# A change to a kernel

A Trainium2 kernel in raw Bass. Each change is traced through the code before it is run; then its result is given, and at the end why.

## The inputs

From the reference program:

~~~python
D_MODEL = 1024
BATCH = 1
SEQ = 512
DEPTH = 1
DEC_BATCH = 8
DEC_SEQ = 1
PAST_LEN = 2048
PAGE_SIZE = 128
F32 = jnp.float32
EPS = 1e-6
N_META = 16
N_BRANCH = 4
BRANCH_W = D_MODEL // N_BRANCH
HA = 4
DVA = BRANCH_W // HA
DQA = DVA // 2
QBLK = 128
HB = 4
DKB = BRANCH_W // HB
DVB = BRANCH_W // HB
RET_CHUNK = 128
ROPE_BASE = 10000.0
WC = BRANCH_W
HC = 4
BWC = WC // HC
CONV_W = 4
LRU_C = 8.0
HD = 4
DVD = BRANCH_W // HD
DKD = DVD // 2
GLA_RANK = 16
GLA_TAU = 16.0
GLA_CHUNK = 16
N_GROUPS = 4
EXP_PER_GROUP = 4
N_EXPERTS = N_GROUPS * EXP_PER_GROUP
TOP_K_IN = 2
D_EXPERT = 256
SPLITS = (HA * 2 * DQA, HA * 2 * DQA, HA * DVA,
          HB * DKB, HB * DKB, HB * DVB, HB * DVB,
          WC, WC,
          HD * DKD, HD * DKD, HD * DVD, HD * DVD, GLA_RANK)
IN_W = sum(SPLITS)
kernel_name = 'hybrid_diffattn_retention_rglru_gla_hmoe_step'
~~~

The reference program's inputs, by name, type and shape:

~~~text
x_prompt: float32 [1, 512, 1024]
x_sample: float32 [8, 1, 1024]
cache_k_a: float32 [1, 160, 128, 4, 64]
cache_v_a: float32 [1, 160, 128, 4, 64]
state_ret: float32 [1, 8, 4, 64, 64]
state_lru_h: float32 [1, 8, 256]
state_lru_conv: float32 [1, 8, 3, 256]
state_gla: float32 [1, 8, 4, 32, 64]
page_table: int32 [8, 16]
meta: float32 [16, 1024]
norm1: float32 [1, 1024]
w_in: float32 [1, 1024, 3088]
qn: float32 [1, 32]
kn: float32 [1, 32]
lam: float32 [1, 4, 32]
an: float32 [1, 64]
rn: float32 [1, 64]
conv_w: float32 [1, 4, 256]
conv_b: float32 [1, 256]
lru_wa: float32 [1, 4, 64, 64]
lru_ba: float32 [1, 256]
lru_wx: float32 [1, 4, 64, 64]
lru_bx: float32 [1, 256]
lru_lam: float32 [1, 256]
gla_w2: float32 [1, 16, 128]
gla_b: float32 [1, 128]
gn: float32 [1, 64]
w_branch: float32 [1, 4, 256, 1024]
w_merge: float32 [1, 1024, 4096]
b_merge: float32 [1, 4096]
w_out: float32 [1, 1024, 1024]
norm2: float32 [1, 1024]
rg_w: float32 [1, 1024, 4]
rg_b: float32 [1, 4]
re_w: float32 [1, 1024, 16]
re_b: float32 [1, 16]
ex_w1: float32 [1, 16, 1024, 256]
ex_w3: float32 [1, 16, 1024, 256]
ex_w2: float32 [1, 16, 256, 1024]
~~~

## The kernel

This version passes the check below. Parts that the changes do not touch are left out, as marked.

~~~python
from contextlib import ExitStack
import concourse.bass as bass
from concourse import mybir
F32 = mybir.dt.float32
I32 = mybir.dt.int32
ALU = mybir.AluOpType
ACT = mybir.ActivationFunctionType
X = mybir.AxisListType.X
P = 128
DM = 1024
KT = DM // P
META, SEQ, DEC = 16, 512, 8
L = META + SEQ
T = L + DEC
HT = T // 2
N = SEQ + DEC
HN = N // 2
NB = 5
TAIL = L - 4 * P
H = 4
PAST, PAGE = 2048, 128
PAGES = PAST // PAGE
HALF = PAGES // 2
SLOTS = PAGES + 1
XT = L + 2 * DEC
NV = 2
GROUPS = 64 // NV
NE = 16
PAIRS = NE // 2
OVER = 8
ROWS = (NE + OVER) * P
RB = N // NB
WCH = 1280
RING = 6
EPS = 1e-6
LAM0 = 0.8 - 0.6
NEG = -1.0e30
C_ID, C_PERM, C_B32, C_B64, C_ONE = 0, 128, 256, 384, 512
C_SEL = 640
C_COS = C_SEL + 159
C_SIN = C_COS + T
C_DT = C_SIN + T
C_MASK = C_DT + H * L
C_DEC = C_MASK + 144
C_GAM = C_DEC + NB * H
C_NEW = C_GAM + 2
C_EPS = C_NEW + 1
C_LT = C_EPS + 1
C_IO = C_LT + P
C_W = C_IO + 16
V_N1, V_N2, V_QN, V_KN, V_AN, V_RN, V_GN = 0, 8, 16, 17, 18, 19, 20
V_CW, V_CB, V_BA, V_BX, V_LL, V_GB, V_BM, V_RB = 22, 30, 32, 34, 36, 38, 39, 71
V_LAM, V_ST = 91, 219
V_WA = V_ST + 64
V_WX = V_WA + 256
V_RW = V_WX + 256
V_DA = V_RW + 160
V_G2 = V_DA + 128
V_W = V_G2 + 128
PROJ = (["AQ0", "AQ1", "AK0", "AK1", "V0", "V1", "V2", "V3", "AMS0", "AMS1", "AMS2", "AMS3",
# ... lines 61 to 67 left out
AT = {name: i for i, name in enumerate(PROJ)}
UNIT0 = AT["BK0"]
CHUNKS = ["AQ0", "AQ1", "AK0", "AK1", "V0", "V1", "V2", "V3", "BQ0", "BQ1", "BK0", "BK1",
          "BG0", "BG1", "CX0", "CX1", "CG0", "CG1", "DQ", "DK", "DV0", "DV1", "DR0", "DR1"]
N_IN = len(CHUNKS)
MERGES = [f"G{n}{m}" for n in "BC" for m in range(KT)] + [f"GD{m}" for m in range(KT)] + [f"GA{m}" for m in range(KT)]
BR = {"A": 0, "B": 2, "C": 4, "D": 6}
CH = CHUNKS + MERGES + ["DP0", "DP1"] + [f"WO{m}" for m in range(KT)]
CAT = {name: i for i, name in enumerate(CH)}
def program(nc, w_in, w_mg, w_dp, w_out, w_13, w_2, x_d, n2_d, xT_d, const_d, vec_d, ret0_d, gla0_d, kc, vc, pt, o):
    with ExitStack() as ctx:
        def sb(name, cols, dt=F32):
            return ctx.enter_context(nc.sbuf_tensor(name, [P, cols], dt))
        def sem(name):
            return ctx.enter_context(nc.semaphore(name))
        def scratch(name, shape):
            return nc.dram_tensor(name, shape, F32, kind="Internal").ap()
# ... lines 85 to 87 left out
        scr_x = scratch("scr_x", (ROWS, DM))
# ... lines 89 to 91 left out
        xn = sb("xn", KT * T)
        ring = sb("ring", RING * WCH)
        sgd = sb("sgd", KT * N)
        qk = sb("qk", 8 * T)
# ... lines 96 to 100 left out
        vtok = sb("vtok", NB * 512)
        br = sb("br", 8 * N)
        kv = sb("kv", SLOTS * 256)
        tmp = sb("tmp", 4288)
        qb = sb("qb", 2144)
# ... lines 106 to 108 left out
        pts = ctx.enter_context(nc.sbuf_tensor("pts", [1, DEC * PAGES], I32))
        itab = ctx.enter_context(nc.sbuf_tensor("itab", [P, 10 + OVER + 1], I32))
        ps = ctx.enter_context(nc.psum_tensor("ps", [P, 8, 512], F32))
        def cc(at, n=1, rows=slice(0, P)):
            return cst[rows, at:at + n]
        def vv(at, n=1, rows=slice(0, P)):
            return vec[rows, at:at + n]
        def view(t, off, *dims):
            n = 1
            for d in dims:
                n *= d
            a = t[:, off:off + n]
            if len(dims) == 1:
                return a
            names = "abcd"[:len(dims)]
            return a.rearrange(f"p ({' '.join(names)}) -> p {' '.join(names)}", **dict(zip(names[1:], dims[1:])))
# ... lines 125 to 157 left out
        S = view(cst, C_DT, DEC, SLOTS, 8)
        W = view(cst, C_DT + 1088, DEC, SLOTS, 4)
# ... lines 160 to 167 left out
        das = sgt[0:16, 0:T]
        hres = [view(tmp, b * DM, DM)[0:RB] for b in range(4)] + [bg[0:RB, 0:DM]]
        tk = [view(xn, b * DM, DM)[0:RB] for b in range(4)] + [cg[0:RB, 0:DM]]
        tT = view(qk, 0, KT, N)
        n2row = dqk[0:RB, 0:DM]
        lg = view(ea, 0, NB, 20)
        rt = view(ea, 100, 20, NB, 4)
        f1, f2, sel, pos = [view(dr, 80 * i, NB, 4, 4) for i in range(4)]
        tot = view(dr, 320, NB, NE)
        ecnt, eov, eend, edel = [view(dr, 400 + 16 * i, NE) for i in range(4)]
        ecmp = view(dr, 464, OVER, NE)
        pos_f, tab_f = view(dr, 600, 10), view(dr, 610, OVER + 1)
        w13b = [view(kv, 0, KT, 512), view(br, 0, KT, 512)]
        w2b = [view(sgd, 0, 2, DM), view(sgd, 2048, 2, DM)]
        xe = [view(ring, DM * i, DM) for i in range(2)]
        xeT = [view(ring, 2 * DM + DM * i, KT, P) for i in range(2)]
        yb = [view(ring, 4 * DM + DM * i, 2, 512) for i in range(2)]
        si = [view(ring, 6 * DM + 256 * i, 256) for i in range(2)]
        hm = [view(ring, 6 * DM + 512 + 256 * i, 256) for i in range(2)]
        hT = [view(cx, 256 * i, 2, P) for i in range(2)]
        y1 = [view(kv, b * DM, DM)[0:RB] for b in range(4)] + [view(xn, 0, DM)[0:RB]]
        y2 = [view(br, b * DM, DM)[0:RB] for b in range(4)] + [view(xn, DM, DM)[0:RB]]
        w_ld = [sem(f"w_ld{i}") for i in range(RING)]
        ld_x, ld_c, ld_v, ld_pt, ld_g0 = sem("ld_x"), sem("ld_c"), sem("ld_v"), sem("ld_pt"), sem("ld_g0")
        ld_rs, ld_q = sem("ld_rs"), sem("ld_q")
        x_sq = sem("x_sq")
        xms, xsd, xn_ok = sem("xms"), sem("xsd"), sem("xn_ok")
        pj, pj_free = sem("pj"), sem("pj_free")
# ... lines 196 to 208 left out
        s_mx, s_mxt, s_mx1, s_mxm, s_sub, s_exp, s_sum, s_tot, s_w = [sem(f"smp{i}") for i in range(9)]
        a_raw, a_osq = sem("a_raw"), sem("a_osq")
        la_z, la_e, la_m, s_dv = sem("la_z"), sem("la_e"), sem("la_m"), sem("s_dv")
        vb_ld = [sem("vb_ld0"), sem("vb_ld1")]
        vb_s0, g_scan, g_st, g_p, g_mm = sem("vb_s0"), sem("g_scan"), sem("g_st"), sem("g_p"), sem("g_mm")
        d_raw, d_sq = sem("d_raw"), sem("d_sq")
        wo, wo_free, ld_x2 = sem("wo"), sem("wo_free"), sem("ld_x2")
        wo_rd = [sem("wo_rd0"), sem("wo_rd1")]
        ld_n2, h_sq, n2_sd, t_ok = sem("ld_n2"), sem("h_sq"), sem("n2_sd"), sem("t_ok")
        tt_t, tt_a, tt_d, lgm = sem("tt_t"), sem("tt_a"), sem("tt_d"), sem("lgm")
        r1, r2, sel_ok, rank_ok, idx_ok = sem("r1"), sem("r2"), sem("sel_ok"), sem("rank_ok"), sem("idx_ok")
        zero_ok, zeroed, xs_ok = sem("zero_ok"), sem("zeroed"), sem("xs_ok")
        m_w13, m_w2 = [sem("m_w13_0"), sem("m_w13_1")], [sem("m_w2_0"), sem("m_w2_1")]
        m_xe, m_yst = [sem("m_xe0"), sem("m_xe1")], [sem("m_yst0"), sem("m_yst1")]
        m_t, m_tev, m_h1, m_si, m_h = sem("m_t"), sem("m_tev"), sem("m_h1"), sem("m_si"), sem("m_h")
        m_ht, m_htev, m_y, m_ya, m_yd = sem("m_ht"), sem("m_htev"), sem("m_y"), sem("m_ya"), sem("m_yd")
        o_go, o_ld, o_t, o_tev, o_h1 = sem("o_go"), sem("o_ld"), sem("o_t"), sem("o_tev"), sem("o_h1")
        o_si, o_h, o_ht, o_htev, o_y, o_ya, o_yd, o_st = [sem(f"o_{k}") for k in ("si", "h", "ht", "htev", "y", "ya", "yd", "st")]
        yg, y_ok = [sem(f"yg{b}") for b in range(NB)], sem("y_ok")
        dch, ach, pch, outs = sem("dch"), sem("ach"), sem("pch"), sem("outs")
        y_out = sem("y_out")
        kv0, ea_ok, rst_out, rs_out = sem("kv0"), sem("ea_ok"), sem("rst_out"), sem("rs_out")
        k_out, par, lam_e, c_st = sem("k_out"), sem("par"), sem("lam_e"), sem("c_st")
        block = ctx.enter_context(nc.Block())
        def on_rows(idx):
            return bass.IndirectOffsetOnAxis(ap=idx, axis=0)
        class Chain:
            def __init__(self, eng, s):
                self.eng, self.s, self.n = eng, s, 0
            def __call__(self, ins):
                self.n += 1
                ins.then_inc(self.s, 1)
                self.eng.wait_ge(self.s, self.n)
        def bank2(pair, w, base=0):
            return ps[:, 2 * pair + base:2 * pair + base + 2, 0:w]
        def fold(a, w):
            return a.rearrange("p (a b) -> p a b", a=2)
        POOL_OUTS = 4
        @block.sync
        def _(sp):
            def reader_done(c):
                name = CH[c]
                if name in MERGES and name[1] != "D":
                    sp.wait_ge(pj, AT["P" + name[1:]] + 1)
                elif name.startswith("DP"):
                    sp.wait_ge(pj, AT[f"PD{4 * int(name[2]) + 3}"] + 1)
                elif name.startswith("WO"):
                    sp.wait_ge(wo_rd[int(name[2])], 1)
                else:
                    sp.wait_ge(pj, AT[name] + 1)
            def chunk(c):
                name = CH[c]
# ... lines 261 to 270 left out
                s = c % RING
                sp.dma_start(ring[:, s * WCH:s * WCH + n], src).then_inc(w_ld[s], 16)
            def cache(j):
                b, half, is_v = j % 16 // 2, j % 2, j // 16
                if j >= 2:
                    i = j - 2
                    sp.wait_ge(*((k_used, i + 1) if i < 16 else (v_used, i - 15)))
                if j == 0:
                    sp.wait_ge(ld_pt, 16)
# ... lines 280 to 292 left out
            def values(j):
                if j >= 2:
                    sp.wait_ge(g_p, j - 1)
                    sp.wait_ge(g_st, j - 1)
                else:
                    sp.wait_ge(s_dv, 16)
                    sp.wait_ge(br_ok, 2)
                for h in range(H):
                    src = scr_dv[h * 64 + j * NV:h * 64 + (j + 1) * NV, :]
                    sp.dma_start(vb[32 * h:32 * h + 32, j % 2, :, :], src.partition_broadcast(32))\
                      .then_inc(vb_ld[j % 2], 16)
# ... lines 304 to 342 left out
            for j in range(2, GROUPS):
                while c < min(CAT["GA0"] + (j - 2) // 4 + 4, len(CH)):
                    chunk(c)
                    c += 1
                values(j)
            while c < len(CH):
                chunk(c)
                c += 1
            sp.wait_ge(g_mm, GROUPS)
            for b in range(NB):
                sp.dma_start(hres[b], x_d[b * RB:(b + 1) * RB, :]).then_inc(ld_x2, 16)
            sp.dma_start(n2row, n2_d.partition_broadcast(RB).rearrange("p a n -> p (a n)")).then_inc(ld_n2, 16)
            sp.wait_ge(br_ok, 4)
            sp.dma_start(w13b[0], w_13[0]).then_inc(m_w13[0], 16)
            sp.wait_ge(pj, len(PROJ))
            sp.dma_start(w13b[1], w_13[1]).then_inc(m_w13[1], 16)
            sp.wait_ge(mg_used, 4 * KT)
            for i in range(2):
                sp.dma_start(w2b[i], w_2[i]).then_inc(m_w2[i], 16)
            sp.wait_ge(xs_ok, 16 * 2 * NB)
            for i in range(2):
                sp.dma_start(xe[i], scr_x[i * P:(i + 1) * P, :]).then_inc(m_xe[i], 16)
            with sp.Fori(1, PAIRS) as q:
                for s in range(2):
                    i = q * 2 + s
                    sp.wait_ge(m_h1, i - 1)
                    sp.dma_start(w13b[s], w_13[bass.ds(i, 1), :, :, :].rearrange("a p k n -> (a p) k n")).then_inc(m_w13[s], 16)
                    sp.wait_ge(m_t, i - 1)
                    sp.dma_start(xe[s], scr_x[bass.ds(i * P, P), :]).then_inc(m_xe[s], 16)
                    sp.wait_ge(m_y, i - 1)
                    sp.dma_start(w2b[s], w_2[bass.ds(i, 1), :, :, :].rearrange("a p k n -> (a p) k n")).then_inc(m_w2[s], 16)
            sp.wait_ge(idx_ok, 1)
            n_over = sp.value_load(itab[0:1, 10 + OVER:11 + OVER], min_val=0, max_val=OVER)
            with sp.If(n_over > 0):
                sp.wait_ge(m_h1, NE)
                sp.wait_ge(m_y, NE)
                sp.wait_ge(m_t, NE)
                with sp.Fori(0, n_over) as i:
                    sp.wait_ge(o_go, i + 1)
                    e = sp.value_load(itab[0:1, bass.ds(i + 10, 1)], min_val=0, max_val=NE - 1)
                    sp.dma_start(w13b[0], w_13[bass.ds(e, 1), :, :, :].rearrange("a p k n -> (a p) k n")).then_inc(o_ld, 16)
                    sp.dma_start(w2b[0], w_2[bass.ds(e, 1), :, :, :].rearrange("a p k n -> (a p) k n")).then_inc(o_ld, 16)
                    sp.dma_start(xe[0], scr_x[bass.ds(i * P + NE * P, P), :]).then_inc(o_ld, 16)
            for b in range(NB):
                sp.wait_ge(y_ok, b + 1)
# ... lines 388 to 390 left out
        def _(pe):
            def loaded(c):
                pe.wait_ge(w_ld[c % RING], 16 * (c // RING + 1))
            def wsl(c, k, n=P):
                s = c % RING * WCH
                return ring[:, s + k * P:s + k * P + n]
            def free(t):
                if t >= 2:
                    pe.wait_ge(pj_free, t - 1)
            def stat(name, lhsT, srcs, hw):
                t = AT[name]
                free(t)
                for h in range(2):
                    for i, s in enumerate(srcs):
                        mm = pe.matmul(ps[:, 2 * (t % 2) + h, 0:hw], lhsT, s[:, h * hw:(h + 1) * hw],
                                       start=(i == 0), stop=(i == len(srcs) - 1))
                mm.then_inc(pj, 1)
            def tiled(name, hw=HT, col0=0):
                t, c = AT[name], CAT[name]
                free(t)
                loaded(c)
                for h in range(2):
                    for k in range(KT):
                        mm = pe.matmul(ps[:, 2 * (t % 2) + h, 0:hw], wsl(c, k),
                                       xnv[:, k, col0 + h * hw:col0 + (h + 1) * hw], start=(k == 0), stop=(k == KT - 1))
                mm.then_inc(pj, 1)
            pe.wait_ge(ld_c, 16)
            for k in range(KT):
# ... lines 419 to 425 left out
            def values_tile(i):
                t, c = AT[f"V{i}"], CAT[f"V{i}"]
                free(t)
                loaded(c)
                for b in range(NB):
                    rows = min(P, T - b * P)
                    for k in range(KT):
                        mm = pe.matmul(ps[0:rows, 2 * (t % 2) + b // 4, (b % 4) * P:(b % 4 + 1) * P],
                                       xnv[:, k, b * P:b * P + rows], wsl(c, k), start=(k == 0), stop=(k == KT - 1))
                mm.then_inc(pj, 1)
            def scores(s):
                h, i = s // 4, s % 4
# ... lines 438 to 451 left out
            def wt_at(b):
                return (6, P * b) if b < 4 else (7, 0)
            def transposes(s):
                i = s % 4
                pe.wait_ge(scomb, s + 1)
                if s >= 1:
                    pe.wait_ge(swt_ev, s)
                if i == 3:
                    pe.wait_ge(sav_ev, s)
                for b in range(i + 2):
                    rows = P if b <= i else META
                    bk, c0 = wt_at(b)
                    mm = pe.transpose(ps[0:rows, bk, c0:c0 + P], prb[:, s % 2, 0, b * P:b * P + rows], ident)
                mm.then_inc(swt, 1)
            def weighted(s):
                h, i = s // 4, s % 4
                pe.wait_ge(swt_ev, s + 1)
                if s >= 1:
                    pe.wait_ge(sav_ev, s)
                if i == 2:
                    pe.wait_ge(sexp, 2 * s + 4)
                for b in range(i + 2):
                    rows = P if b <= i else META
                    mm = pe.matmul(ps[64 * (h % 2):64 * (h % 2) + 64, 7, 384:512], vt[0:rows, b, h * 64:h * 64 + 64],
                                   wtb[0:rows, s % 2, b, :], start=(b == 0), stop=(b == i + 1))
                mm.then_inc(sav, 1)
            def extras(name):
                s = AT[name] - UNIT0
                if s == 0:
                    pe.wait_ge(a_ok, 4)
                if 2 <= s < 18:
                    weighted(s - 2)
                if 1 <= s < 17:
                    transposes(s - 1)
                if 0 <= s < 16:
                    scores(s)
            for name in PROJ[:AT["LA"] + 1]:
# ... lines 489 to 496 left out
                elif name.startswith("AMS"):
                    pe.wait_ge(a_sq, int(name[3]) + 1)
                    stat(name, cc(C_B32, P), [asq[:, int(name[3]), :]], HT)
                elif name.startswith("ROT"):
                    pe.wait_ge(pj_free, AT["BK1"] + 1)
                    stat(name, cc(C_PERM, P), [bqk[:, int(name[3]), :]], HT)
                elif name == "DA":
                    free(t)
                    for h in range(2):
                        for k in range(KT):
                            mm = pe.matmul(ps[0:16, 2 * (t % 2) + h, 0:HT], vv(V_DA + 16 * k, 16),
                                           xnv[:, k, h * HT:(h + 1) * HT], start=(k == 0), stop=(k == KT - 1))
                    mm.then_inc(pj, 1)
                elif name == "LA":
                    free(t)
                    pe.wait_ge(pj_free, AT["DA"] + 1)
                    for h in range(2):
                        mm = pe.matmul(ps[:, 2 * (t % 2) + h, 0:HT], vv(V_G2, P, slice(0, 16)),
                                       das[:, h * HT:(h + 1) * HT], start=True, stop=True)
                    mm.then_inc(pj, 1)
                else:
                    tiled(name)
# ... lines 519 to 527 left out
            def ret_scores(u):
                h, j = units[u]
                rows, t0 = min(P, L - j * P), max(META, j * P)
                r = slice(64 * (h % 2), 64 * (h % 2) + 64)
                if u >= 2:
                    pe.wait_ge(at_w, u - 1)
                pe.matmul(ps[0:rows, 4 + u % 2, 0:L - t0], bqk[r, 2 + h // 2, j * P:j * P + rows],
                          bqk[r, h // 2, t0:L], start=True, stop=True).then_inc(at_s, 1)
            def ret_out(u):
                h, j = units[u]
                rows, t0 = min(P, L - j * P), max(META, j * P)
                pe.wait_ge(at_w, u + 1)
                pe.matmul(ps[64 * (h % 2):64 * (h % 2) + 64, 6 + h // 2, t0 - META:SEQ],
                          vt[0:rows, j, 256 + h * 64:256 + h * 64 + 64], atb[0:rows, u % 2, 0:L - t0],
                          start=(j == 0), stop=(j == NB - 1)).then_inc(at_o, 1)
# ... lines 543 to 579 left out
            def gate_tile(n, m):
                tiled(f"G{n}{m}", HN, META)
            def branch_tile(n, m):
# ... lines 583 to 588 left out
                for h in range(2):
                    for k in range(2):
                        w = (wsl(CAT["DP0"] + m // 4, (m % 4) * 2 + k) if n == "D" else wsl(CAT[f"G{n}{m}"], KT + k))
                        mm = pe.matmul(ps[:, 2 * (t % 2) + h, 0:HN], w,
                                       brv[:, BR[n] + k, h * HN:(h + 1) * HN], start=(k == 0), stop=(k == 1))
                mm.then_inc(pj, 1)
            for i, n in enumerate("BC"):
                for m in range(KT):
# ... lines 597 to 602 left out
            pe.wait_ge(s_mx1, 1)
            pe.matmul(ps[:, 5, 0:64], mxb, cst[0:64, C_ID:C_ID + 64], start=True, stop=True).then_inc(s_mxm, 1)
            gate_tile("D", 0)
            pe.wait_ge(s_sum, 1)
            pe.matmul(ps[:, 5, 64:128], cc(C_ONE, P), sm, start=True, stop=True).then_inc(s_tot, 1)
            gate_tile("D", 1)
            pe.wait_ge(s_w, 1)
            def sample_values(j):
                b, half = j // 2, j % 2
                ns = HALF + half
                pe.wait_ge(kv_ld[half], (128, 144)[half] * (DEC + b + 1))
                for s in range(ns):
                    for t in range(2):
                        mm = pe.matmul(ps[:, 4 + t, 256 + 2 * b:256 + 2 * b + 2], kvb[half][:, s, t * P:(t + 1) * P],
                                       W[:, b, half * HALF + s, 2 * t:2 * t + 2],
                                       start=(half == 0 and s == 0), stop=(half == 1 and s == ns - 1))
                mm.then_inc(v_used, 1)
# ... lines 620 to 630 left out
            def gla(j):
                pe.wait_ge(g_p, j + 1)
                for i in range(NV):
                    v = j * NV + i
                    g, v32 = v // 32, v % 32
                    lhsT = cst[:, C_SEL + 31 - v32:C_SEL + 31 - v32 + P]
                    pe.matmul(ps[:, 6 + g, 0:SEQ], lhsT, pbv[:, j % 2, i, 0:SEQ], start=(v32 == 0), stop=(v32 == 31))
                    mm = pe.matmul(ps[:, 4, g * DEC:(g + 1) * DEC], lhsT, pbv[:, j % 2, i, SEQ + 1:L:2],
                                   start=(v32 == 0), stop=(v32 == 31))
                mm.then_inc(g_mm, 1)
# ... lines 641 to 654 left out
            pe.wait_ge(mg_used, 4 * KT)
            pe.wait_ge(pj_free, len(PROJ))
            for c8 in range(8):
                half, kp = c8 // 4, c8 % 4
# ... lines 659 to 682 left out
            for b in range(NB):
                pe.wait_ge(tt_a, b + 1)
                pe.wait_ge(tt_d, b + 1)
                for k in range(KT):
                    mm = pe.matmul(ps[0:RB, 6, b * 32:b * 32 + 20], tT[:, k, b * RB:(b + 1) * RB],
                                   vv(V_RW + 20 * k, 20), start=(k == 0), stop=(k == KT - 1))
            mm.then_inc(lgm, 1)
            pe.wait_ge(sel_ok, 1)
            selm = sel[0:RB].rearrange("p b g e -> p (b g e)")
            pe.matmul(ps[0:RB, 4, 0:NB * NE], cst[0:RB, C_LT:C_LT + RB], selm, start=True, stop=True)
            pe.matmul(ps[:, 5, 0:NB * NE], cst[0:RB, C_ONE:C_ONE + P], selm, start=True, stop=True).then_inc(rank_ok, 1)
            def rows_T(s):
                for k in range(KT):
                    mm = pe.transpose(ps[:, k // 4, (k % 4) * P:(k % 4 + 1) * P], xe[s][:, k * P:(k + 1) * P], ident)
                return mm
            def hidden(s):
                for k in range(KT):
                    mm = pe.matmul(ps[:, 2 + s, :], xeT[s][:, k, :], w13b[s][:, k, :], start=(k == 0), stop=(k == KT - 1))
                return mm
            def hidden_T(s):
                for f in range(2):
                    mm = pe.transpose(ps[:, 4 + s, f * P:(f + 1) * P], hm[s][:, f * P:(f + 1) * P], ident)
                return mm
            def outputs(s):
                for n in range(2):
                    for f in range(2):
                        mm = pe.matmul(ps[:, 6 + n, :], hT[s][:, f, :], w2b[s][:, f, n * 512:(n + 1) * 512],
                                       start=(f == 0), stop=(f == 1))
                return mm
            def step(q, s, last=False):
                i, o_ = q * 2 + s, 1 - s
                def end_h():
                    pe.wait_ge(m_h, i)
                    hidden_T(o_).then_inc(m_ht, 1)
                def end_y():
                    pe.wait_ge(m_htev, i)
                    pe.wait_ge(m_w2[o_], q * 16 + 16 * s)
                    if not (isinstance(i, int) and i < 2):
                        pe.wait_ge(m_ya, i - 1)
                        pe.wait_ge(m_yd, i - 1)
                    outputs(o_).then_inc(m_y, 1)
                first = isinstance(i, int) and i == 0
                if not first:
                    end_h()
                pe.wait_ge(m_tev, i + 1)
                pe.wait_ge(m_w13[s], q * 16 + 16)
                hidden(s).then_inc(m_h1, 1)
                if not last:
                    pe.wait_ge(m_xe[o_], q * 16 + 16 * s + 16)
                    rows_T(o_).then_inc(m_t, 1)
                if not first:
                    end_y()
            pe.wait_ge(m_xe[0], 16)
            rows_T(0).then_inc(m_t, 1)
            step(0, 0)
            step(0, 1)
            with pe.Fori(1, PAIRS - 1) as q:
                step(q, 0)
                step(q, 1)
            step(PAIRS - 1, 0)
            step(PAIRS - 1, 1, last=True)
            pe.wait_ge(m_h, NE)
            hidden_T(1).then_inc(m_ht, 1)
            pe.wait_ge(m_htev, NE)
            pe.wait_ge(m_w2[1], 16 * PAIRS)
            pe.wait_ge(m_ya, NE - 1)
            pe.wait_ge(m_yd, NE - 1)
            outputs(1).then_inc(m_y, 1)
            pe.wait_ge(idx_ok, 1)
            n_over = pe.value_load(itab[0:1, 10 + OVER:11 + OVER], min_val=0, max_val=OVER)
            with pe.If(n_over > 0):
                pe.wait_ge(m_ya, NE)
                pe.wait_ge(m_yd, NE)
                with pe.Fori(0, n_over) as i:
                    pe.wait_ge(o_ld, i * 48 + 48)
                    rows_T(0).then_inc(o_t, 1)
                    pe.wait_ge(o_tev, i + 1)
                    hidden(0).then_inc(o_h1, 1)
                    pe.wait_ge(o_h, i + 1)
                    hidden_T(0).then_inc(o_ht, 1)
                    pe.wait_ge(o_htev, i + 1)
                    outputs(0).then_inc(o_y, 1)
        @block.scalar
        def _(act):
            link = Chain(act, ach)
            act.dma_start(cst[:, :], const_d).then_inc(ld_c, 16)
            act.dma_start(vec[:, :], vec_d).then_inc(ld_v, 16)
            act.wait_ge(ld_x, 16)
            for k in range(KT):
                if k >= 2:
                    act.wait_ge(xms, k - 1)
                act.activation(view(kv, (k % 2) * T, T), xraw[:, k, :], ACT.Square).then_inc(x_sq, 1)
            act.wait_ge(ld_c, 16)
            act.wait_ge(ld_v, 16)
            eps = cc(C_EPS)
            act.wait_ge(xms, KT)
            act.activation(fold(view(kv, 0, T), HT), bank2(2, HT), ACT.Sqrt, bias=eps, scale=1.0 / DM).then_inc(xsd, 1)
            act.activation(xxs[:, :, :, 0:3], view(vec, V_ST, 2, DEC, 3), ACT.Copy).then_inc(c_st, 1)
            act.wait_ge(par, 1)
# ... lines 782 to 784 left out
            def ready(name):
                act.wait_ge(pj, AT[name] + 1)
                return 2 * (AT[name] % 2)
            def pair(name, w):
                b = ready(name)
                return ps[:, b:b + 2, 0:w]
            def copy(name, dst, w, func=ACT.Copy, **kw):
                act.activation(fold(dst, w), pair(name, w), func, **kw).then_inc(pj_free, 1)
            def spread(name, dst, off=0, scale=1.0, smp=None):
                b = ready(name)
                act.activation(dst[:, off:off + HT], ps[:, b, 0:HT], ACT.Copy, scale=scale)
                act.activation(dst[:, off + HT:off + L], ps[:, b + 1, 0:L - HT], ACT.Copy, scale=scale)
                act.activation(smp, ps[:, b + 1, L - HT:HT], ACT.Copy, scale=scale).then_inc(pj_free, 1)
            def exps(s):
# ... lines 799 to 802 left out
                for m in range(2):
                    act.wait_ge(smx, 2 * s + (2 if i == 3 else m + 1))
                    nb = sc[:, 8 + 2 * (s % 2) + m:9 + 2 * (s % 2) + m]
                    ins = act.activation(prb[:, s % 2, m, 0:min(n, 512)], ps[:, 4 + m, 0:min(n, 512)], ACT.Exp, bias=nb,
# ... lines 807 to 812 left out
            def wt_copy(s):
                i = s % 4
                act.wait_ge(swt, s + 1)
                if s >= 2:
                    act.wait_ge(sav, s - 1)
                act.activation(wtb[:, s % 2, 0:i + 1, :], ps[:, 6, 0:(i + 1) * P].rearrange("p (a b) -> p a b", b=P),
                               ACT.Copy)
                src = ps[0:META, 7, 0:P] if i == 3 else ps[0:META, 6, P * (i + 1):P * (i + 2)]
                act.activation(wtb[0:META, s % 2, i + 1, :], src, ACT.Copy).then_inc(swt_ev, 1)
            for name in PROJ[:AT["LA"] + 1]:
                t = AT[name]
# ... lines 824 to 916 left out
            def merge(n, m, i):
                if i >= 2:
                    act.wait_ge(mg_used, i - 1)
                if i == 0:
                    act.wait_ge(br_ok, 1)
                copy(f"G{n}{m}", sgtv[:, i % 2, :], HN, ACT.Sigmoid, bias=vv(V_BM + 8 * "ABCD".index(n) + m))
                copy(f"P{n}{m}", ptv[:, i % 2, :], HN)
                act.wait_ge(pj_free, AT[f"P{n}{m}"] + 1)
                act.sem_inc(mg, 1)
# ... lines 926 to 962 left out
            for b in range(NB):
                act.wait_ge(wo_free, NB + b + 1)
                if b:
                    act.wait_ge(h_sq, b)
                act.activation(sgt[0:RB, 0:DM], hres[b], ACT.Square, accum_out=sc[0:RB, 40 + b:41 + b]).then_inc(h_sq, 1)
            act.wait_ge(h_sq, NB)
            act.activation(sc[0:RB, 45:50], sc[0:RB, 40:45], ACT.Sqrt, bias=cst[0:RB, C_EPS:C_EPS + 1], scale=1.0 / DM)\
# ... lines 970 to 978 left out
            def rows_copy(s):
                return act.activation(xeT[s].rearrange("p (a k) n -> p a (k n)", a=2), ps[:, 0:2, :], ACT.Copy)
            def silu(s):
                return act.activation(si[s], ps[:, 2 + s, 0:256], ACT.Silu)
            def out_copy(s):
                return act.activation(yb[s][:, 0, :], ps[:, 6, :], ACT.Copy)
            def step(q, s, last=False):
                i, o_ = q * 2 + s, 1 - s
                act.wait_ge(m_h1, i + 1)
                silu(s).then_inc(m_si, 1)
                if not last:
                    act.wait_ge(m_t, i + 2)
                    rows_copy(o_).then_inc(m_tev, 1)
                if isinstance(i, int) and i == 0:
                    return
                act.wait_ge(m_y, i)
                if not (isinstance(i, int) and i < 3):
                    act.wait_ge(m_yst[o_], q * 16 - (16 if s == 0 else 0))
                out_copy(o_).then_inc(m_ya, 1)
            act.wait_ge(m_t, 1)
            rows_copy(0).then_inc(m_tev, 1)
            step(0, 0)
# ... lines 1001 to 1007 left out
            step(PAIRS - 1, 1, last=True)
            act.wait_ge(m_y, NE)
            act.wait_ge(m_yst[1], 16 * (PAIRS - 1))
            out_copy(1).then_inc(m_ya, 1)
            act.wait_ge(idx_ok, 1)
            n_over = act.value_load(itab[0:1, 10 + OVER:11 + OVER], min_val=0, max_val=OVER)
            with act.If(n_over > 0):
                act.wait_ge(m_yst[0], 16 * PAIRS)
                with act.Fori(0, n_over) as i:
                    act.wait_ge(o_t, i + 1)
                    rows_copy(0).then_inc(o_tev, 1)
                    act.wait_ge(o_h1, i + 1)
                    silu(0).then_inc(o_si, 1)
                    act.wait_ge(o_y, i + 1)
                    out_copy(0).then_inc(o_ya, 1)
        @block.vector
        def _(dve):
# ... lines 1025 to 1058 left out
            def causal_max(s):
                i = s % 4
                n = META + P * (i + 1)
                for m in range(2):
# ... lines 1063 to 1067 left out
                    if i < 3:
                        dve.tensor_reduce(nb, main[:, 0:k], X, ALU.max, negate=True).then_inc(smx, 1)
                    else:
                        dve.wait_ge(sco, 2 * s + 2)
# ... lines 1072 to 1088 left out
            def av_copy(s):
                h, i = s // 4, s % 4
                dve.wait_ge(sav, s + 1)
                if s == 0:
                    dve.wait_ge(zeroed, 16 * (NE + 2 * OVER))
                r = slice(64 * (h % 2), 64 * (h % 2) + 64)
                dve.tensor_copy(brv[r, h // 2, P * i:P * (i + 1)], ps[r, 7, 384:512]).then_inc(sav_ev, 1)
            def rotate(i):
                dve.wait_ge(pj_free, AT[f"ROT{i}"] + 1)
                link(tt(rot[:, i % 2, :], rot[:, i % 2, :], cc(C_SIN, T), ALU.mult))
                link(tt(bqk[:, i, :], bqk[:, i, :], cc(C_COS, T), ALU.mult))
                tt(bqk[:, i, :], bqk[:, i, :], rot[:, i % 2, :], ALU.add).then_inc(rot_ok, 1)
# ... lines 1101 to 1207 left out
            def gla(j):
                v = vb[:, j % 2, :, :]
                dve.wait_ge(vb_s0, j + 1)
                link(tt(v, v, kx, ALU.mult))
                vf = v.rearrange("p a t -> p (a t)")
                link(dve.tensor_tensor_scan(vf, ea[:, :], vf, 0.0, ALU.mult, ALU.add))
                dve.sem_inc(g_scan, 1)
                if j >= 2:
                    dve.wait_ge(g_mm, j - 1)
                tt(pbv[:, j % 2, :, :], v[:, :, META:XT], qx, ALU.mult).then_inc(g_p, 1)
            def a_norm():
                for t in range(2):
                    dve.wait_ge(pj_free, AT[f"AOS{t}"] + 1)
                    link(dve.reciprocal(osd[:, t, :], osd[:, t, :]))
                    ins = stt(brv[:, t, :], brv[:, t, :], sc[:, 22:23], osd[:, t, :], ALU.mult, ALU.mult)
                ins.then_inc(br_ok, 1)
# ... lines 1224 to 1244 left out
            for b in range(NB):
                dve.wait_ge(tt_t, b + 1)
                dve.tensor_copy(tT[:, 4:8, b * RB:(b + 1) * RB],
                                ps[:, 2 * (b % 2) + 1, :].rearrange("p (k n) -> p k n", n=P)[:, :, 0:RB]).then_inc(tt_d, 1)
            dve.wait_ge(lgm, 1)
            R = slice(0, RB)
            l_ = lg[R, :, :]
# ... lines 1252 to 1255 left out
            def first_of(oh, eq, c):
                link(dve.tensor_copy(oh[:, :, 0:1], eq[:, :, 0:1]))
                link(dve.tensor_copy(c, eq[:, :, 0:1]))
                for i in range(1, 4):
                    link(tt(oh[:, :, i:i + 1], eq[:, :, i:i + 1], c, ALU.is_gt))
                    link(tt(c, c, eq[:, :, i:i + 1], ALU.max))
# ... lines 1262 to 1324 left out
            def h_mult(s):
                return tt(hm[s], si[s], ps[:, 2 + s, 256:512], ALU.mult)
            def hT_copy(s):
                return dve.tensor_copy(hT[s].rearrange("p f n -> p (f n)"), ps[:, 4 + s, 0:256])
            def out_copy(s):
                return dve.tensor_copy(yb[s][:, 1, :], ps[:, 7, :])
            def step(q, s):
                i, o_ = q * 2 + s, 1 - s
                if not (isinstance(i, int) and i == 0):
                    dve.wait_ge(m_ht, i)
                    hT_copy(o_).then_inc(m_htev, 1)
                dve.wait_ge(m_si, i + 1)
                h_mult(s).then_inc(m_h, 1)
                if isinstance(i, int) and i == 0:
                    return
                dve.wait_ge(m_y, i)
                if not (isinstance(i, int) and i < 3):
                    dve.wait_ge(m_yst[o_], q * 16 - (16 if s == 0 else 0))
                out_copy(o_).then_inc(m_yd, 1)
            step(0, 0)
            step(0, 1)
# ... lines 1346 to 1350 left out
            dve.wait_ge(m_ht, NE)
            hT_copy(1).then_inc(m_htev, 1)
            dve.wait_ge(m_y, NE)
            dve.wait_ge(m_yst[1], 16 * (PAIRS - 1))
            out_copy(1).then_inc(m_yd, 1)
            n_over = dve.value_load(itab[0:1, 10 + OVER:11 + OVER], min_val=0, max_val=OVER)
            with dve.If(n_over > 0):
                dve.wait_ge(m_yst[0], 16 * PAIRS)
                with dve.Fori(0, n_over) as i:
                    dve.wait_ge(o_si, i + 1)
                    h_mult(0).then_inc(o_h, 1)
                    dve.wait_ge(o_ht, i + 1)
                    hT_copy(0).then_inc(o_htev, 1)
                    dve.wait_ge(o_y, i + 1)
                    out_copy(0).then_inc(o_yd, 1)
            for b in range(NB):
# ... lines 1367 to 1370 left out
        def _(pool):
# ... lines 1372 to 1382 left out
            for i in range(NE + OVER):
                pool.dma_start(scr_x[i * P:(i + 1) * P, :], zero).then_inc(zeroed, 16)
            for i in range(NE, NE + OVER):
                pool.dma_start(scr_y[i * P:(i + 1) * P, :], zero).then_inc(zeroed, 16)
# ... lines 1387 to 1401 left out
            def merge(i, n, m):
                pool.wait_ge(mg, i + 1)
                p_ = ptv[:, i % 2, :]
                g = sgv[:, m, :] if n == "D" else sgtv[:, i % 2, :]
                if i < KT:
                    pool.tensor_tensor(acc[:, m, :], g, p_, ALU.mult).then_inc(mg_used, 1)
                else:
                    link(pool.tensor_tensor(p_, g, p_, ALU.mult))
                    pool.tensor_tensor(acc[:, m, :], acc[:, m, :], p_, ALU.add).then_inc(mg_used, 1)
# ... lines 1411 to 1415 left out
            def fill(j):
                pool.wait_ge(vb_ld[j % 2], 64 * (j // 2 + 1))
                pool.tensor_copy(vb[:, j % 2, :, L:XT:2], view(g0, 0, 64, DEC)[:, j * NV:(j + 1) * NV, :]).then_inc(vb_s0, 1)
            def states(j):
                pool.wait_ge(g_scan, j + 1)
                pool.tensor_copy(gst[:, :, j * NV:(j + 1) * NV].rearrange("p n v -> p v n"), vb[:, j % 2, :, L - 1:XT:2])\
                    .then_inc(g_st, 1)
# ... lines 1423 to 1443 left out
            def store(q, s):
                i = q * 2 + s
                pool.wait_ge(m_ya, i + 1)
                pool.wait_ge(m_yd, i + 1)
                dst = scr_y[i * P:(i + 1) * P, :] if isinstance(i, int) else scr_y[bass.ds(i * P, P), :]
                pool.dma_start(dst, yb[s].rearrange("p a n -> p (a n)")).then_inc(m_yst[s], 16)
# ... lines 1450 to 1503 left out
_OUT = {"y": (N, DM), "k": (P, 2, T), "v": (T, 256), "ret_p": (64, H, 64), "ret_s": (P, 2, DEC, 64),
        "c": (P, 2, 36), "gla": (P, 1 + DEC, 64)}
def kernel(**inputs):
# ... lines 1507 to 1510 left out
    def cols(v):
        return np.ascontiguousarray(v.reshape(-1, P).T)
    def tiles(w):
        return w.reshape(KT, P, -1).transpose(1, 0, 2)
# ... lines 1515 to 1528 left out
    w_13 = np.concatenate([a["ex_w1"][0].reshape(NE, KT, P, 256), a["ex_w3"][0].reshape(NE, KT, P, 256)], 3).transpose(0, 2, 1, 3)
    w_2 = a["ex_w2"][0].reshape(NE, 2, P, DM).transpose(0, 2, 1, 3)
# ... lines 1531 to 1534 left out
    v[:, V_QN], v[:, V_KN] = np.tile(a["qn"][0], 4), np.tile(a["kn"][0], 4)
    v[:, V_AN], v[:, V_RN] = np.tile(a["an"][0], 2), np.tile(a["rn"][0], 2)
    v[:, V_GN], v[:, V_GN + 1] = np.tile(a["gn"][0][:32], 4), np.tile(a["gn"][0][32:], 4)
# ... lines 1538 to 1561 left out
    for name, arr in (("w_in", w_in), ("w_mg", w_mg), ("w_dp", w_dp), ("w_out", w_out), ("w_13", w_13), ("w_2", w_2),
# ... lines 1563 to 1567 left out
        args.append(nc.dram_tensor("in_" + name, arr.shape, mybir.dt.from_np(arr.dtype), kind="ExternalInput").ap())
    o = {k: nc.dram_tensor("out_" + k, s, F32, kind="ExternalOutput").ap() for k, s in _OUT.items()}
# ... lines 1570 to 1586 left out
~~~

## The check

Each version is built for the chip and then run in the instruction-level simulator with its race detector on. The run must end, and the outputs must be finite and agree with the reference within bounds. A version can fail by a data race, a semaphore race, a deadlock, NaN or inf, wrong values, a read of memory that it has not written, or a refusal by the build. The simulator fills memory that was never written with NaN and refuses most reads of bytes that still belong to an earlier tile. The race detector takes semaphore waits and drains, with what follows from them, as order. Queue order serves between TensorE's matmuls and transposes, except in the row-tile case below; on another engine it does not order a compute instruction's write after an earlier compute instruction's read, whatever the distance. It also counts as data races, when nothing orders them, two engines on one PSUM bank and 32-partition quadrant, reads included; two matmuls from different row tiles of one tiling mode into one bank and quadrant; and two Pool instructions in which different Q7 cores both read or both write the same 16 partitions, the cores being counted from each operand's start partition. A wait on an engine's compute instruction covers its earlier compute instructions. Most reads of SBUF or PSUM bytes last written under another tensor's name are refused, padding included.

## Change 1, to the kernel above

~~~diff
--- before.py
+++ after.py
@@ -27,6 +27,7 @@
 GROUPS = 64 // NV
 NE = 16
 PAIRS = NE // 2
+DEEP = 4
 OVER = 8
 ROWS = (NE + OVER) * P
 RB = N // NB
@@ -177,8 +178,8 @@
         ecnt, eov, eend, edel = [view(dr, 400 + 16 * i, NE) for i in range(4)]
         ecmp = view(dr, 464, OVER, NE)
         pos_f, tab_f = view(dr, 600, 10), view(dr, 610, OVER + 1)
-        w13b = [view(kv, 0, KT, 512), view(br, 0, KT, 512)]
-        w2b = [view(sgd, 0, 2, DM), view(sgd, 2048, 2, DM)]
+        w13b = [view(t, 0, KT, 512) for t in (kv, br, qk, xn)]
+        w2b = [view(sgd, 0, 2, DM), view(sgd, 2 * DM, 2, DM), view(qb, 0, 2, DM), view(vtok, 0, 2, DM)]
         xe = [view(ring, DM * i, DM) for i in range(2)]
         xeT = [view(ring, 2 * DM + DM * i, KT, P) for i in range(2)]
         yb = [view(ring, 4 * DM + DM * i, 2, 512) for i in range(2)]
@@ -218,7 +219,7 @@
         tt_t, tt_a, tt_d, lgm = sem("tt_t"), sem("tt_a"), sem("tt_d"), sem("lgm")
         r1, r2, sel_ok, rank_ok, idx_ok = sem("r1"), sem("r2"), sem("sel_ok"), sem("rank_ok"), sem("idx_ok")
         zero_ok, zeroed, xs_ok = sem("zero_ok"), sem("zeroed"), sem("xs_ok")
-        m_w13, m_w2 = [sem("m_w13_0"), sem("m_w13_1")], [sem("m_w2_0"), sem("m_w2_1")]
+        m_w = [sem(f"m_w{i}") for i in range(DEEP)]
         m_xe, m_yst = [sem("m_xe0"), sem("m_xe1")], [sem("m_yst0"), sem("m_yst1")]
         m_t, m_tev, m_h1, m_si, m_h = sem("m_t"), sem("m_tev"), sem("m_h1"), sem("m_si"), sem("m_h")
         m_ht, m_htev, m_y, m_ya, m_yd = sem("m_ht"), sem("m_htev"), sem("m_y"), sem("m_ya"), sem("m_yd")
@@ -352,25 +353,33 @@
             for b in range(NB):
                 sp.dma_start(hres[b], x_d[b * RB:(b + 1) * RB, :]).then_inc(ld_x2, 16)
             sp.dma_start(n2row, n2_d.partition_broadcast(RB).rearrange("p a n -> p (a n)")).then_inc(ld_n2, 16)
+            def expert(i, w):
+                w1, w2 = (w_13[i], w_2[i]) if isinstance(i, int) else \
+                    [m[bass.ds(i, 1), :, :, :].rearrange("a p k n -> (a p) k n") for m in (w_13, w_2)]
+                sp.dma_start(w13b[w], w1).then_inc(m_w[w], 16)
+                sp.dma_start(w2b[w], w2).then_inc(m_w[w], 16)
+            def rows(i, s):
+                src = scr_x[i * P:(i + 1) * P, :] if isinstance(i, int) else scr_x[bass.ds(i * P, P), :]
+                sp.dma_start(xe[s], src).then_inc(m_xe[s], 16)
             sp.wait_ge(br_ok, 4)
-            sp.dma_start(w13b[0], w_13[0]).then_inc(m_w13[0], 16)
-            sp.wait_ge(pj, len(PROJ))
-            sp.dma_start(w13b[1], w_13[1]).then_inc(m_w13[1], 16)
             sp.wait_ge(mg_used, 4 * KT)
-            for i in range(2):
-                sp.dma_start(w2b[i], w_2[i]).then_inc(m_w2[i], 16)
+            expert(0, 0)
+            expert(1, 1)
+            sp.wait_ge(lgm, 1)
+            expert(2, 2)
             sp.wait_ge(xs_ok, 16 * 2 * NB)
-            for i in range(2):
-                sp.dma_start(xe[i], scr_x[i * P:(i + 1) * P, :]).then_inc(m_xe[i], 16)
-            with sp.Fori(1, PAIRS) as q:
-                for s in range(2):
-                    i = q * 2 + s
-                    sp.wait_ge(m_h1, i - 1)
-                    sp.dma_start(w13b[s], w_13[bass.ds(i, 1), :, :, :].rearrange("a p k n -> (a p) k n")).then_inc(m_w13[s], 16)
-                    sp.wait_ge(m_t, i - 1)
-                    sp.dma_start(xe[s], scr_x[bass.ds(i * P, P), :]).then_inc(m_xe[s], 16)
-                    sp.wait_ge(m_y, i - 1)
-                    sp.dma_start(w2b[s], w_2[bass.ds(i, 1), :, :, :].rearrange("a p k n -> (a p) k n")).then_inc(m_w2[s], 16)
+            rows(0, 0)
+            rows(1, 1)
+            expert(3, 3)
+            with sp.Fori(1, NE // DEEP) as q:
+                for w in range(DEEP):
+                    sp.wait_ge(m_t, q * DEEP + (w - 3))
+                    rows(q * DEEP + (w - 2), w % 2)
+                    sp.wait_ge(m_y, q * DEEP + (w - DEEP + 1))
+                    expert(q * DEEP + w, w)
+            for i in (NE - 2, NE - 1):
+                sp.wait_ge(m_t, i - 1)
+                rows(i, i % 2)
             sp.wait_ge(idx_ok, 1)
             n_over = sp.value_load(itab[0:1, 10 + OVER:11 + OVER], min_val=0, max_val=OVER)
             with sp.If(n_over > 0):
@@ -695,59 +704,52 @@
                 for k in range(KT):
                     mm = pe.transpose(ps[:, k // 4, (k % 4) * P:(k % 4 + 1) * P], xe[s][:, k * P:(k + 1) * P], ident)
                 return mm
-            def hidden(s):
+            def hidden(s, w):
                 for k in range(KT):
-                    mm = pe.matmul(ps[:, 2 + s, :], xeT[s][:, k, :], w13b[s][:, k, :], start=(k == 0), stop=(k == KT - 1))
+                    mm = pe.matmul(ps[:, 2 + s, :], xeT[s][:, k, :], w13b[w][:, k, :], start=(k == 0), stop=(k == KT - 1))
                 return mm
             def hidden_T(s):
                 for f in range(2):
                     mm = pe.transpose(ps[:, 4 + s, f * P:(f + 1) * P], hm[s][:, f * P:(f + 1) * P], ident)
                 return mm
-            def outputs(s):
+            def outputs(s, w):
                 for n in range(2):
                     for f in range(2):
-                        mm = pe.matmul(ps[:, 6 + n, :], hT[s][:, f, :], w2b[s][:, f, n * 512:(n + 1) * 512],
+                        mm = pe.matmul(ps[:, 6 + n, :], hT[s][:, f, :], w2b[w][:, f, n * 512:(n + 1) * 512],
                                        start=(f == 0), stop=(f == 1))
                 return mm
-            def step(q, s, last=False):
-                i, o_ = q * 2 + s, 1 - s
-                def end_h():
+            def step(q, w):
+                i, s, o_ = q * DEEP + w, w % 2, 1 - w % 2
+                first, last = (isinstance(i, int) and i == n for n in (0, NE - 1))
+                if not first:
                     pe.wait_ge(m_h, i)
                     hidden_T(o_).then_inc(m_ht, 1)
-                def end_y():
-                    pe.wait_ge(m_htev, i)
-                    pe.wait_ge(m_w2[o_], q * 16 + 16 * s)
-                    if not (isinstance(i, int) and i < 2):
-                        pe.wait_ge(m_ya, i - 1)
-                        pe.wait_ge(m_yd, i - 1)
-                    outputs(o_).then_inc(m_y, 1)
-                first = isinstance(i, int) and i == 0
-                if not first:
-                    end_h()
                 pe.wait_ge(m_tev, i + 1)
-                pe.wait_ge(m_w13[s], q * 16 + 16)
-                hidden(s).then_inc(m_h1, 1)
+                pe.wait_ge(m_w[w], q * 32 + 32)
+                hidden(s, w).then_inc(m_h1, 1)
                 if not last:
-                    pe.wait_ge(m_xe[o_], q * 16 + 16 * s + 16)
+                    pe.wait_ge(m_xe[o_], q * (8 * DEEP) + 16 * ((w + 1) // 2 + 1))
                     rows_T(o_).then_inc(m_t, 1)
                 if not first:
-                    end_y()
+                    end(i, w)
+            def end(i, w):
+                pe.wait_ge(m_htev, i)
+                if not (isinstance(i, int) and i < 2):
+                    pe.wait_ge(m_ya, i - 1)
+                    pe.wait_ge(m_yd, i - 1)
+                outputs((w - 1) % 2, (w - 1) % DEEP).then_inc(m_y, 1)
             pe.wait_ge(m_xe[0], 16)
             rows_T(0).then_inc(m_t, 1)
-            step(0, 0)
-            step(0, 1)
-            with pe.Fori(1, PAIRS - 1) as q:
-                step(q, 0)
-                step(q, 1)
-            step(PAIRS - 1, 0)
-            step(PAIRS - 1, 1, last=True)
+            for w in range(DEEP):
+                step(0, w)
+            with pe.Fori(1, NE // DEEP - 1) as q:
+                for w in range(DEEP):
+                    step(q, w)
+            for w in range(DEEP):
+                step(NE // DEEP - 1, w)
             pe.wait_ge(m_h, NE)
             hidden_T(1).then_inc(m_ht, 1)
-            pe.wait_ge(m_htev, NE)
-            pe.wait_ge(m_w2[1], 16 * PAIRS)
-            pe.wait_ge(m_ya, NE - 1)
-            pe.wait_ge(m_yd, NE - 1)
-            outputs(1).then_inc(m_y, 1)
+            end(NE, 0)
             pe.wait_ge(idx_ok, 1)
             n_over = pe.value_load(itab[0:1, 10 + OVER:11 + OVER], min_val=0, max_val=OVER)
             with pe.If(n_over > 0):
@@ -757,11 +759,11 @@
                     pe.wait_ge(o_ld, i * 48 + 48)
                     rows_T(0).then_inc(o_t, 1)
                     pe.wait_ge(o_tev, i + 1)
-                    hidden(0).then_inc(o_h1, 1)
+                    hidden(0, 0).then_inc(o_h1, 1)
                     pe.wait_ge(o_h, i + 1)
                     hidden_T(0).then_inc(o_ht, 1)
                     pe.wait_ge(o_htev, i + 1)
-                    outputs(0).then_inc(o_y, 1)
+                    outputs(0, 0).then_inc(o_y, 1)
         @block.scalar
         def _(act):
             link = Chain(act, ach)
~~~

### Trace

1. The hunks in order.
- `DEEP = 4` is a new constant.
- `w13b` becomes four views of 8 x 512 = 4096 columns, over `kv`, `br`, `qk`, `xn`. `w2b` becomes four views of 2048 columns, over `sgd` twice, `qb`, `vtok`.
- `m_w13` and `m_w2` give way to `m_w[0..3]`.
- In the sync block, `expert` puts two DMAs on `m_w[w]` and `rows` loads `xe[s]`. The prologue waits and the loop are rewritten.
- In the tensor block, `hidden` and `outputs` take a weight slot `w`, and `step` runs over `DEEP` slots. The tail becomes `end(NE, 0)`, and the overflow calls use slot 0.
- The scalar, vector and Pool loops and the PSUM banks keep their form.

2. Bounds. `kv` has 17 x 256 = 4352 columns, `br` 8 x 520 = 4160, `qk` 8 x 536 = 4288, `xn` 4288. All hold 4096. `qb` has 2144 and `vtok` 5 x 512 = 2560, and both hold 2048. The second `sgd` view ends at 4096 of 4160. No SBUF is added and two semaphores (`m_w13`, `m_w2`) x 2 become four, so that count is unchanged.

3. Do two DMAs on one semaphore let a wait pass early? The tensor engine waits `m_w[w] >= q * 32 + 32`. With q=0 this is 32, which needs both full increments of 16. The next pair on slot 0 is issued after `sp.wait_ge(m_y, q * DEEP + (w - DEEP + 1))`, which is 1 for q=1, w=0. The first `m_y` comes from `outputs(0, 0)` in step 1, after step 0 waited for 32. The Trainium skill's DMA page warns of two in-flight DMAs sharing a semaphore. Here only the total of the pair is waited on, and the next pair starts after that wait. The count is sound.

4. Is a weight slot refilled too early? For q=2, w=3 the expert is 11 and the slot held expert 7. The wait is `m_y >= 8`, and the eighth `m_y` is `outputs` of expert 7. It follows `hidden` of expert 7 on the same engine, so both `w13b[3]` and `w2b[3]` are free. For q=3, w=3 the wait is 12 and expert 11 is done. The last index is 15.

5. Rows. The prologue loads rows 0 and 1. For q=1, w=0: `m_t >= 1`, then rows 2 into `xe[0]`; the first `m_t` is `rows_T(0)` of rows 0. For q=2, w=1: `m_t >= 6`, then rows 7 into `xe[1]`; rows 5 were the sixth transpose. For q=3, w=3: `m_t >= 12`, rows 13. The tail loads rows 14 after `m_t >= 13` and rows 15 after 14. The parity `w % 2` equals that of `w - 2`.

6. Does the tensor engine wait for the right rows? Step i transposes rows i+1. Step 0 waits `m_xe[1] >= 16`. Step 1 waits `m_xe[0] >= 32`, met by rows 2. Step 3 waits `m_xe[0] >= 48`, met by rows 4. Step 4 (q=1, w=0) waits `m_xe[1] >= 32 + 16 = 48`, met by rows 5, the third load on that semaphore. Step 14 (q=3, w=2) waits 96 + 32 = 128, the eighth load. Step 15 is `last` and skips it. The counts match.

7. Can the new queue order lock up? Before the SP queue waits on `m_y >= 4q + w - 3` it has issued rows 4q + w - 2. That `m_y` falls in step 4q + w - 3, whose transpose needs exactly those rows. Its weights are for expert 4q + w - 3, issued three turns before. At q=1, w=1: rows 3 are issued, then `m_y >= 2`, which comes in step 2, which needs rows 3 and `m_w[2]`. That progresses. The tail rows have no `m_y` wait in front.

8. The tail of the tensor engine. `end(NE, 0)` waits `m_htev >= 16`, `m_ya` and `m_yd >= 15`, and calls `outputs(-1 % 2, -1 % 4)`, that is `outputs(1, 3)`. Expert 15 has hidden slot 1 and weight slot 3. In step 4 `end(4, 0)` gives the same pair for expert 3. Steps 0 and 1 skip the drain waits, as i < 2 is an integer there. `first` and `last` are false for loop values. `w2b` needs no wait of its own, since `m_w` covered it.

9. The prologue for slots 0 and 1. The wait `pj >= len(PROJ)` is gone, and `br` is now written after `mg_used >= 32`. The last merge follows `mg`, which follows `act.wait_ge(pj_free, AT[f"P{n}{m}"] + 1)`, which follows that product's `pj`. So the `brv` reads are behind it. `br_ok >= 4` remains, and `sgd` keeps its merge wait.

10. Slot 2. `qk` holds `tT`, 4160 columns. Its printed late reader is the router matmul, whose last instruction raises `lgm`, and SP waits `lgm >= 1`. Writers of `tT` are behind `tt_a` and `tt_d`. `lgm` needs `hres`, `n2row` and WO chunks, all issued earlier on SP, so no cycle forms. `qb` has 4 x 536 columns, though its view is left out. Merging, WO and the router come after the retention matmuls on the tensor engine, so those reads are done at `lgm`.

11. Slot 3, `xn`. `tk[0..3]` fills columns 0 to 4095. The tensor engine transposed them before `lgm`, and the scatters finish at `xs_ok >= 160`, ten DMAs. `y1[4]` and `y2[4]` lie in `xn` too. Their gathers need rows of `scr_y` from every expert, whose stores wait on `m_ya` and `m_yd`, so on expert 15's matmuls. That overlap closes with the dependence on the stores.

12. Slot 3, `vtok`. Who still reads it? `weighted` and `ret_out` read `vt`, and both are long over. There is another reader: output `v`, (T, 256), must leave for DRAM, and the A values are columns 0 to 255 of each `vt` block. The source and completion semaphore of that store are in left-out lines. A store reading `vtok` must be known complete before `expert(3, 3)`, since the ordering a kernel author has is the completion semaphore (the Trainium skill's DMA page).

13. Which wait could supply that? SP has `br_ok`, `mg_used`, `lgm` and `xs_ok`. The names `k_out`, `rst_out`, `rs_out` and `y_out` suggest own semaphores for k, ret_p, ret_s and y. That leaves v, c and gla for `outs`. `POOL_OUTS = 4` fits a v store in two parts (512 rows and a tail) plus c and gla. A wait for all of `outs` would likely be late. No printed line waits on `outs` before `expert(3, 3)`, and no printed late user of `vtok` in the old kernel would have demanded one. Engine progress on `vt` says nothing of a DMA's read. A hidden wait remains possible.

14. Weighing. The ring arithmetic, the tail, and slots 0 to 2 hold on the printed lines. The riskiest new access is the write of `w2b[3]` over `vtok` against the store of `v`, then `w2b[2]` over `qb`. If nothing shows the store complete before `expert(3, 3)`, the detector should report a DMA read and a DMA write of the same SBUF bytes that nothing orders, whatever the time between them. The values themselves would likely be right. The forecast leans to that race, with real doubt because the store is not printed.

Verdict before the run: it fails with a data race (chance of passing: 45 in 100).

### Result

The version passed the check.

## Why change 1 passed

A near version deadlocked:

~~~text
DeadlockException: Deadlock detected!
simulate(): machine quiescent with 53 timeline(s) still parked — deadlock:
  core 0 I-10058: parked on SemWait { wait: SyncWait { sync_type: semaphore, id: 219, ant_name: Some("m_y"), wait_mode: sem_ge_reg, wait_value: None, wait_reg: Some("SP_tmp_4046") }, receive_overhead_ns: 0 }
  core 0 I-6704: parked on SemWait { wait: SyncWait { sync_type: semaphore, id: 208, ant_name: Some("m_xe0"), wait_mode: sem_ge_imm, wait_value: Some(32), wait_reg: None }, receive_overhead_ns: 29 }
  core 0 I-7712: parked on SemWait { wait: SyncWait { sync_type: semaphore, id: 212, ant_name: Some("m_t"), wait_mode: sem_ge_imm, wait_val
~~~

From that version to this one:

~~~diff
--- before.py
+++ after.py
@@ -374,7 +374,8 @@
             with sp.Fori(1, NE // DEEP) as q:
                 for w in range(DEEP):
+                    sp.wait_ge(m_t, q * DEEP + (w - 3))
+                    rows(q * DEEP + (w - 2), w % 2)
                     sp.wait_ge(m_y, q * DEEP + (w - DEEP + 1))
                     expert(q * DEEP + w, w)
-                    rows(q * DEEP + (w - 2), w % 2)
             for i in (NE - 2, NE - 1):
                 sp.wait_ge(m_t, i - 1)
~~~

The easiest place to break is the order inside the SP loop. A wait blocks every later instruction of that block, so each turn must issue the rows the tensor engine needs before waiting for `m_y`. `rows(q * DEEP + (w - 2), w % 2)` stands before `sp.wait_ge(m_y, q * DEEP + (w - DEEP + 1))`. At q=1, w=0 rows 2 go out after `m_t >= 1`; step 1 then sees `m_xe[0] >= 32` and `end(1, 1)` raises `m_y` to 1. The same holds each turn: `m_y` number 4q + w - 3 needs rows 4q + w - 2.

The near version waited for `m_y` first and issued the rows last. The message shows I-10058 parked on `m_y` through `SP_tmp_4046`, and I-6704 parked on `m_xe0` at 32. That value fits `pe.wait_ge(m_xe[o_], ...)` of step 1, which precedes `end(i, w)`. SP waits for an `m_y` that comes only after rows 2, and rows 2 sit behind that wait. I-7712, on `m_t`, is likely the scalar engine's `act.wait_ge(m_t, i + 2)` further down the same chain; the text is cut before its value. The rule comes from the code and the message.

On a chip. No chip run of this version is shown, and a pass in the simulator leaves that open.

The trace in hindsight. Step 14 went wrong; step 12 only stated what a store reading `vtok` would require. Step 13 deduced a store of `v` counted on `outs` from semaphore names and from `POOL_OUTS = 4`, and placed its wait late. The pass shows no unordered store under `w2b[3]`. Step 13 allowed for a hidden wait, but step 14 leaned to the race as if a wait not printed did not exist. The printed code showed no unordered reader of `vtok`: `weighted` and `ret_out` precede the router matmuls on the tensor engine, and `sp.wait_ge(lgm, 1)` and `sp.wait_ge(xs_ok, 16 * 2 * NB)` stand before `expert(3, 3)`. On those lines the forecast should have been a pass, with the store named as an open point.

The recount finds the other numbers right: the slot reuse of step 4, the `m_t` values of step 5 and the `m_xe` values of step 6 (32, 48, 48, 128). Step 7 reached the real risk and closed it correctly, with `m_y >= 2` needing rows 3. Step 14 then let a conjecture outrank it.

To carry over. When a change deepens a weight prefetch but keeps row buffers two deep on one queue, take the first loop turn and check that everything needed to produce the awaited count was issued before that wait.
